# A change to a kernel

A Trainium2 kernel in Tile. Each change is traced through the code before it is run; then its result is given, and at the end why.

## The inputs

From the reference program:

~~~python
D_MODEL = 1024
BATCH = 1
SEQ = 256
DEPTH = 2
HEAD_DIM = 64
BRANCH_WIDTH = D_MODEL
N_BRANCH = 3
SSM_INNER = BRANCH_WIDTH
SSM_HEAD_DIM = 64
SSM_HEADS = SSM_INNER // SSM_HEAD_DIM
SSM_GROUPS = 4
SSM_HEADS_PER_GROUP = SSM_HEADS // SSM_GROUPS
SSM_STATE = 128
SSM_CONV_DIM = SSM_INNER + 2 * SSM_GROUPS * SSM_STATE
CONV_WIDTH = 4
SSD_CHUNK = 128
SWA_HEADS = BRANCH_WIDTH // HEAD_DIM
SWA_KV_HEADS = 4
SWA_GROUP = SWA_HEADS // SWA_KV_HEADS
SWA_WINDOW = 128
SWA_BLOCK = 128
FOX_HEADS = BRANCH_WIDTH // HEAD_DIM
FOX_BLOCK = 128
ROPE_THETA = 10000.0
NORM_EPS = 1e-6
IN_SIZES = (SSM_CONV_DIM, SSM_INNER, SSM_HEADS,
            SWA_HEADS * HEAD_DIM, SWA_KV_HEADS * HEAD_DIM, SWA_KV_HEADS * HEAD_DIM, BRANCH_WIDTH,
            FOX_HEADS * HEAD_DIM, FOX_HEADS * HEAD_DIM, FOX_HEADS * HEAD_DIM, FOX_HEADS, BRANCH_WIDTH,
            N_BRANCH * D_MODEL)
N_IN = sum(IN_SIZES)
DEPTH_2 = 1
MEM_LEN = 256
SSM_WIDTH = 512
SSM_GROUP = 16
SSM_STATE_2 = 64
def setup_inputs(seed=0):
    out = dict(first_inputs(seed))
    for name, value in second_inputs(seed + 1).items():
        if name != "x":
            out[name + "_2"] = value
    return out
def setup_inputs(seed=0):
    import zlib
    import numpy as np
    out = dict(_drawn_inputs(seed))
    spreads = {}
    factors = {'sinks': 3.731,
     'g_mem_2': 8.0,
     'lam_re_2': 64.0,
     'log_dt_2': 173.504,
     'c_im_2': 28.816,
     'g_q_2': 26.126,
     'g_k_2': 35.378,
     'g_qm_2': 6.594,
     'g_km_2': 7.961,
     'b_group_2': 52.976,
     'b_expert_2': 36.951,
     'lam_im_2': 8.0,
     'b_re_2': 8.0,
     'b_im_2': 8.0,
     'c_re_2': 8.0,
     'w_glu_2': 4.385,
     'g_ffn_2': 6.909}
    for name, (base, spread) in spreads.items():
        noise = np.random.default_rng([zlib.crc32(name.encode()), seed]).standard_normal(out[name].shape)
        drawn = base * np.exp(spread * noise) if base else spread * noise
        out[name] = __import__('jax').numpy.asarray(drawn.astype(out[name].dtype))
    for name, factor in factors.items():
        out[name] = (out[name] * factor).astype(out[name].dtype)
    return out
~~~

## The kernel

This version passes the check below. Parts that the changes do not touch are left out, as marked.

~~~python
import math
from contextlib import ExitStack, contextmanager
import numpy as np
import concourse.bass as bass
import concourse.tile as tile
from concourse import mybir
from concourse._compat import with_exitstack
import concourse._compat as _compat
def _warn_once_fixed(msg, *args, **kwargs):
    kwargs.pop("level", None)
_compat.warn_once_per_call_stack = _warn_once_fixed
_compat.log.warn_once_per_call_stack = _warn_once_fixed
# ... lines 13 to 25 left out
RAWX, RAWE = 4, 2
HP = 60
# ... lines 28 to 41 left out
def host_consts():
# ... lines 43 to 56 left out
    inv = np.float32(10000.0) ** (-np.arange(0, 64, 2, dtype=np.float32) / np.float32(64))
    ang = (pos[:, None] * inv[None, :]).astype(np.float32)
    c["rope"] = np.stack([np.cos(ang), np.sin(ang)]).astype(np.float32)
    inv2 = (1.0 / (np.float32(10000.0) ** (np.arange(0, 64, 2, dtype=np.float32) / np.float32(64)))).astype(np.float32)
    c["inv"] = inv2[None, :]
# ... lines 62 to 74 left out
    OFF2[_n] = _o
    _o += _s
# ... lines 77 to 93 stand in the diff
"""
TWO_PI = 6.283185
def bcast_rows(ap, n, p=128):
    return bass.AP(tensor=ap.tensor, offset=ap.offset, ap=[[0, p], [1, n]])
@with_exitstack
def tile_model(ctx: ExitStack, tc: tile.TileContext, I: dict, out: bass.AP):
    nc = tc.nc
    V, S, G, T = nc.vector, nc.scalar, nc.gpsimd, nc.tensor
    const = ctx.enter_context(tc.tile_pool(name="const", bufs=1))
# ... lines 103 to 109 stand in the diff
    lay = phase.enter_context(ExitStack())
    lc = lay.enter_context(tc.tile_pool(name="lc", bufs=1))
    common = {"th", "P", "PT", "cva", "cvt", "rstd", "rstd3", "ss", "nm", "es", "lsum"}
    def wtile(shape, dt, name, bufs=2):
        return (scope[0] if name in common else scope[-1]).tile(shape, dt, name=name, bufs=bufs)
    @contextmanager
    def scoped(name):
        with tc.tile_pool(name=name, bufs=2) as p:
            scope.append(p)
            yield
            scope.pop()
    def mm(o, l, r, start, stop):
        T.matmul(o, l, r, start=start, stop=stop)
# ... lines 123 to 125 left out
    with tc.high_priority(100000):
        nc.sync.dma_start(x[:, 0], I["x"][0, 0:128, :])
        nc.sync.dma_start(row0, bcast_rows(I["norm_w"][0], 1024))
# ... lines 129 to 144 left out
        masks = wtile([128, 3, 128], F32, name="th")
# ... lines 146 to 156 left out
    raws = [lambda: wp.tile([128, 2, 512], F32, name="wraw", bufs=RAW)]
    halves = [(lambda: wp.tile([128, 2, 512], F32R, name="whi", bufs=WHI),
               lambda: wp.tile([128, 2, 512], F32R, name="wlo", bufs=WLO))]
    wcount, scount, share, knob = [0], [0], [SH1], [0]
# ... lines 161 to 173 left out
    def wsplit(raw, n):
        scount[0] += 1
        hi, lo = (f() for f in halves[scount[0] % len(halves)])
# ... lines 177 to 180 left out
    def packed(ps, raw, xT):
        hi, lo = (w.rearrange("p a (b n) -> p (a b) n", b=4) for w in wsplit(raw, 512))
# ... lines 183 to 187 left out
    def proj_tok(xT, src, c0, n, evict, KT=8):
        hv = wload(src, c0, n, KT)
        ps = [psum.tile([128, 512], F32, name="proj", bufs=3) for _ in range(2)]
        for i, (hi, lo) in enumerate(hv):
# ... lines 192 to 202 left out
    def proj_fm(xT, src, c0, n, evict, KT=8):
        for b0 in range(0, n // 128, 2):
            ps = [psum.tile([128, 512], F32, name="proj", bufs=3) for _ in range(2)]
            for k0 in range(0, KT, 4):
                hi, lo = (w.rearrange("p a (b n) -> p (a b) n", n=256)
                          for w in wpiece4(src, k0, c0 + b0 * 128))
                xh, xl = xT[k0 // 4]
                for b in range(2):
                    cs = slice(b * 128, b * 128 + 128)
# ... lines 212 to 223 left out
    def proj_plain(xf, src, c0, n, evict, KT=8):
        ps = [psum.tile([128, 512], F32, name="proj", bufs=3) for _ in range(2)]
        for k0 in range(0, KT, 2):
# ... lines 227 to 237 left out
    def unit(claim=False, dt=F32):
        u = act.tile([128, 1024], dt, name="u", bufs=16)
        if claim:
            G.memset(u[:, 0:1].bitcast(F32), 0.0)
        return u
# ... lines 243 to 245 left out
        hi, lo = half
        tt = slice(t * 128, t * 128 + 128)
        ps = psum.tile([128, 4, 128], F32, name="tp", bufs=2)
# ... lines 249 to 262 left out
        S.activation(dst, xt, AF.Square, accum_out=ss)
        r = rstd_of(ss, 1, 1024)
        V.scalar_tensor_tensor(dst, xt, r[:, 0:1], w_ap, op0=OP.mult, op1=OP.mult)
    def load_row(ap, n, name="rowb", bufs=1):
        w = (const.tile if name == "rowb" else wtile)([128, n], F32, name=name, bufs=bufs)
        nc.sync.dma_start(w, bcast_rows(ap, n))
        return w
# ... lines 270 to 280 left out
        th = wtile([128, 512], F32, name="th")
        S.activation(th, ps, AF.Tanh, scale=0.5)
        V.scalar_tensor_tensor(th, th, 1.0, ps, op0=OP.add, op1=OP.mult)
# ... lines 284 to 291 left out
    def attn_heads(heads, scores, vsrc, pv, pcol, nS, l_out, sink=None, masks=None):
        nb = nS // 128
        nh = len(heads)
        sc = psum.tile([128, 512], F32, name="sc", bufs=2)
# ... lines 296 to 314 left out
        tp = psum.tile([128, 4, 128], F32, name="tp", bufs=2)
# ... lines 316 to 323 left out
    def head_norm(dst, pv, lsum, f=0.5, nh=8):
# ... lines 325 to 327 left out
    def layer(l):
# ... lines 329 to 356 left out
            dps = psum.tile([128, 512], F32, name="proj", bufs=3)
# ... lines 358 to 379 left out
            tp = psum.tile([128, 4, 128], F32, name="tp", bufs=2)
# ... lines 381 to 388 left out
            cw = wtile([128, 5, 16], F32, name="cw", bufs=1)
# ... lines 390 to 393 left out
            tp = psum.tile([128, 4, 128], F32, name="tp", bufs=2)
# ... lines 395 to 421 left out
            pv = psum.tile([128, 512], F32, name="pv", bufs=1)
# ... lines 423 to 454 left out
                tp = psum.tile([128, 4, 128], F32, name="tp", bufs=2)
# ... lines 456 to 461 left out
        def a_ssd(c, t):
# ... lines 463 to 465 left out
                    ps = psum.tile([128, 512], F32, name="sc", bufs=2)
# ... lines 467 to 471 left out
            pv = psum.tile([128, 512], F32, name="pv", bufs=1)
            nh = 4 // (t + 1)
            for h0 in range(8 * c, 8 * c + 8, nh):
                ps = psum.tile([128, 512], F32, name="sc", bufs=2)
# ... lines 476 to 487 left out
                E = G if knob[0] and (h0 // nh) % knob[0] == knob[0] - 1 else V
# ... lines 489 to 500 left out
            sq = wtile([128, 512], F32, name="th")
# ... lines 502 to 518 left out
        def rope(dst, src, t, nh):
# ... lines 520 to 522 left out
            u = wtile([128, 512], F32, name="th")
            uv = u[:, :nh * 32].rearrange("p (h d) -> p h d", h=nh)
            E = G if knob[0] else V
# ... lines 526 to 531 left out
        def b_rope(t):
# ... lines 533 to 540 left out
            qr = unit()
# ... lines 542 to 546 left out
                tp = psum.tile([128, 4, 128], F32, name="tp", bufs=2)
# ... lines 548 to 550 left out
            tp = psum.tile([128, 4, 128], F32, name="tp", bufs=2)
# ... lines 552 to 560 left out
            pv = psum.tile([128, 512], F32, name="pv", bufs=1)
# ... lines 562 to 575 left out
        def z(i, c):
# ... lines 577 to 581 left out
            proj_tok(xT, W, OFF1["abc"[i] + "z"] + 512 * c, 512, lambda t, ps: mul_silu2(y[:, t], ps))
# ... lines 583 to 586 left out
        def gate(i, c):
            gb = load_row(I["gate_bias"][l, i, 512 * c:512 * c + 512], 512, name="gb", bufs=2)
# ... lines 589 to 592 left out
            proj_tok(xT, W, OFF1["gates"] + 1024 * i + 512 * c, 512, ev_g)
        def pr(i, c):
            if "m" not in Q:
                Q["m"] = merged_tiles()
            cs, gt, first = slice(512 * c, 512 * c + 512), gts[i, c], ("m", c) not in Q
            E = G if knob[0] else V
            Q["m", c] = True
            def ev_p(t, ps):
                m = Q["m"][t][:, cs]
                if first:
                    V.scalar_tensor_tensor(m, gt[:, t], 1.0, ps, op0=OP.add, op1=OP.mult)
                else:
                    V.scalar_tensor_tensor(gt[:, t], gt[:, t], 1.0, ps, op0=OP.add, op1=OP.mult)
# ... lines 606 to 612 stand in the diff
        for t in range(2):
            for c in range(2):
                tsplit(merged[t][:, 512 * c:512 * c + 512], t, pair[c], scale=0.5)
        return pair
    def layer_out(l, pair):
        for c in range(2):
            cs = slice(512 * c, 512 * c + 512)
# ... lines 620 to 632 stand in the diff
        V.tensor_scalar(nn, nn, -MAGIC, None, op0=OP.add)
        c1 = 6.28125
        c2 = float(np.float32(round((2 * math.pi - c1) * 2 ** 21) / 2 ** 21))
        c3 = 2 * math.pi - c1 - c2
# ... lines 637 to 658 stand in the diff
        V.tensor_scalar(ph, p, MAGIC, -MAGIC, op0=OP.add, op1=OP.add)
        V.tensor_sub(p, p, ph)
# ... lines 661 to 667 stand in the diff
        w = unit()
        n = w[:, 0:512]
        av, bv = arg[:, 0:512], w[:, 512:1024]
        full = [128, 2, 16, 16]
        tb = tsm[:, :, None, :].to_broadcast(full)
        def times(dst, src):
            V.tensor_tensor(dst.rearrange("p (k j t) -> p k j t", k=2, j=16), tb,
                            src[:, None, :, None].to_broadcast(full), op=OP.mult)
# ... lines 676 to 679 left out
        times(bv, pl)
        V.tensor_add(av, av, bv)
# ... lines 682 to 697 stand in the diff
        V.scalar_tensor_tensor(dst, t1, -0.693359375, dst, op0=OP.mult, op1=OP.add)
        V.scalar_tensor_tensor(dst, t1, 2.12194440e-4, dst, op0=OP.mult, op1=OP.add)
        V.tensor_scalar(t1, t1, -127.0, 127.0, op0=OP.max, op1=OP.min)
        V.tensor_scalar(t3, t1, 127.0, 8388608.0, op0=OP.add, op1=OP.mult)
        V.tensor_scalar(t2, dst, 1.0 / 5040, None, op0=OP.mult)
        for k in (720, 120, 24, 6, 2, 1):
# ... lines 704 to 718 stand in the diff
        V.reciprocal(dt, dt)
        V.tensor_mul(t1, n_re, lam[:, 0])
        V.tensor_mul(t2, n_im, lam[:, 1])
        V.tensor_add(t1, t1, t2)
        V.tensor_mul(f[:, 0], t1, dt)
        V.tensor_mul(t1, n_im, lam[:, 0])
        V.tensor_mul(t2, n_re, lam[:, 1])
# ... lines 726 to 754 stand in the diff
            bbf = self.bb.rearrange("p i c n -> p (i c n)")
            for a in range(2):
                ps_ = slice(64 * a, 64 * a + 64)
                for c, op in ((0, OP.subtract), (1, OP.add)):
                    base = bbf[ps_, 128 * c + 16 * a:128 * c + 16 * a + 16]
# ... lines 760 to 773 stand in the diff
            for c in range(2):
                T.transpose(tp[:, c, :], z[:, c].rearrange("p a d -> p (a d)"), ident)
# ... lines 776 to 787 stand in the diff
                               ap=[list(base.ap[0]), [stride, 2], [0, 16], [1, 16]])
            tu = unit()
            tw, tx = tu[:, 0:512], tu[:, 512:1024]
            v4 = lambda t: t.rearrange("p (c a b) -> p c a b", c=2, a=16)
            ca, sa = (cs[:, k + 256 + 16 * j:k + 272 + 16 * j][:, None, :, None].to_broadcast(full)
                      for k in (256, 848))
# ... lines 794 to 799 stand in the diff
            for c in range(2):
                mm(bu[:, 256 * c:256 * c + 256], self.bT[q][:, 2 * i + c, :], self.u[:, q, :], True, True)
            w, h = unit(), unit()
            A, B = w[:, 0:512], w[:, 512:1024]
            v2 = lambda t: t.rearrange("p (c s) -> p c s", c=2)
            hr, hi, m = h[:, 0:256], h[:, 256:512], h[:, 512:1024]
            V.tensor_tensor(v2(A), v2(bu), ct, op=OP.mult)
            V.tensor_tensor(v2(B), v2(bu), st, op=OP.mult)
            F.tensor_add(hr, A[:, 0:256], B[:, 256:512])
            F.tensor_sub(hi, A[:, 256:512], B[:, 0:256])
            rb = self.r[:, j:j + 1].to_broadcast([128, 256])
            V.tensor_tensor_scan(m[:, 0:256], rb, hr, 0.0, op0=OP.mult, op1=OP.add)
            V.tensor_tensor_scan(m[:, 256:512], rb, hi, 0.0, op0=OP.mult, op1=OP.add)
            V.tensor_tensor(v2(A), v2(m), ct, op=OP.mult)
            V.tensor_tensor(v2(B), v2(m), st, op=OP.mult)
            o = self.h[q][i // 2][:, 512 * (i % 2):512 * (i % 2) + 512]
            E.tensor_sub(o[:, 0:256], A[:, 0:256], B[:, 256:512])
            E.tensor_add(o[:, 256:512], B[:, 0:256], A[:, 256:512])
        def end(self, q):
# ... lines 819 to 826 stand in the diff
            V.tensor_mul(t, y, y)
            V.tensor_scalar(t, t, 0.044715, 1.0, op0=OP.mult, op1=OP.add)
# ... lines 829 to 831 left out
        def glu(self):
            out_ = unit().rearrange("p (q s) -> p q s", q=4)
            raw = [raw_piece(I["w_glu_2"][0], 0, 512, k0) for k0 in (0, 2)]
            for b0 in (0, 2):
                ps = [psum.tile([128, 512], F32, name="proj", bufs=3) for _ in range(2)]
                for b in range(2):
                    cs = slice(128 * (b0 + b), 128 * (b0 + b) + 128)
                    for K in range(4):
                        mm(ps[b][:, :256], raw[K // 2][:, K % 2, cs], self.u[:, K, :], K == 0, K == 3)
                for b in range(2):
                    th = wtile([128, 256], F32, name="cva")
                    S.activation(th, ps[b][:, :256], AF.Tanh, scale=0.25)
                    V.scalar_tensor_tensor(out_[:, b0 + b, :], th, 1.0, self.u[:, b0 + b, :], op0=OP.add, op1=OP.mult)
            return out_
    def rms_heads(src, nh, hd, grow, dst):
        sq = wtile([128, 512], F32, name="th")
# ... lines 848 to 857 left out
        else:
            S.activation(sq[:, :n], src, AF.Square)
            V.tensor_reduce(ss[:, :nh], sq[:, :n].rearrange("p (h d) -> p h d", h=nh), axis=AX.X, op=OP.add)
            rs = rstd_of(ss[:, :nh], nh, hd)
# ... lines 862 to 868 stand in the diff
        V.tensor_mul(dst[:, :, 0:32], x1, c)
        V.tensor_mul(uv, x2, s)
        V.tensor_sub(dst[:, :, 0:32], dst[:, :, 0:32], uv)
        V.tensor_mul(dst[:, :, 32:64], x2, c)
        V.tensor_mul(uv, x1, s)
        V.tensor_add(dst[:, :, 32:64], dst[:, :, 32:64], uv)
    def unit_row(ap):
        w = unit()
        nc.sync.dma_start(w, bcast_rows(ap, 1024))
# ... lines 878 to 890 left out
    def mem_kv(pair):
        kmT = unit().rearrange("p (j s) -> p j s", j=4)
        vm = unit().rearrange("p (t d) -> p t d", t=2)
        gk = load_row(I["g_km_2"][0], 128, name="gkm", bufs=1)
        def ev(t, ps):
            k = wtile([128, 512], F32, name="P")
            rms_heads(ps, 4, 128, gk, k)
            tp = psum.tile([128, 4, 128], F32, name="tp", bufs=2)
            for j in range(4):
                T.transpose(tp[:, j, :], k[:, j * 128:j * 128 + 128], ident)
            S.copy(kmT[:, :, t * 128:t * 128 + 128], tp)
        proj_tok(pair, I["w_mem_kv_2"][0], 0, 512, ev)
        proj_tok(pair, I["w_mem_kv_2"][0], 512, 512, lambda t, ps: S.copy(vm[:, t], ps))
        return kmT, vm
    def final_norm(wb):
        for t in range(2):
# ... lines 907 to 909 left out
            r = rstd_of(ss, 1, 1024)
# ... lines 911 to 917 stand in the diff
            if pair is not None:
                wf = load_row(I["final_norm_w"], 1024)
# ... lines 920 to 931 stand in the diff
                final_norm(wf)
        def normed():
            nonlocal xT, xf
            xf = [unit().rearrange("p (k s) -> p k s", k=4) for _ in range(2)]
            xT = normT(x, None, wm, xf)
        def memory_kv():
            nonlocal kmT, vm
            kmT, vm = mem_kv(mpair)
        def inputs():
            nonlocal u_fm
            u_fm = unit().rearrange("p (q s) -> p q s", q=4)
            proj_fm(xT, W, OFF2["u"], 512, lambda b, ps: S.copy(u_fm[:, b, :], ps))
            s5.start(u_fm)
        gq = load_row(I["g_q_2"][0], 64, name="gq", bufs=1)
        V.tensor_scalar(gq, gq, 0.125, None, op0=OP.mult)
        gk = load_row(I["g_k_2"][0], 64, name="gk", bufs=1)
        gqm = load_row(I["g_qm_2"][0], 128, name="gqm", bufs=1)
# ... lines 949 to 951 left out
        qr, qT, iT, kT, vk = [], None, None, None, ()
        vd = wtile([128, 2, 64], F32, name="vd", bufs=1)
        wi = wtile([128, 2, 4], F32, name="wi", bufs=1)
        def ev_kv(t, ps):
# ... lines 956 to 977 stand in the diff
            iT = unit().rearrange("p (j s) -> p j s", j=4)
            kT = unit().rearrange("p (j s) -> p j s", j=4)
            G.memset(kT, 0.0)
            proj_tok(xT, W, OFF2["k"], 452, ev_kv)
            for t in range(2):
                tt = slice(t * 128, t * 128 + 128)
                tp = psum.tile([128, 4, 128], F32, name="tp", bufs=2)
                for j in range(4):
                    T.transpose(tp[:, j, :], qr[t][:, 512 + j * 128:640 + j * 128], ident)
                S.copy(iT[:, 0:2, tt], tp[:, 0:2, :])
# ... lines 988 to 990 left out
        def queries():
            nonlocal qT
            qT = unit().rearrange("p (j s) -> p j s", j=4)
            proj_tok(xT, W, OFF2["q"], 512, ev_q)
            for t in range(2):
                tp = psum.tile([128, 4, 128], F32, name="tp", bufs=2)
                for j in range(4):
                    T.transpose(tp[:, j, :], qr[t][:, j * 128:j * 128 + 128], ident)
                S.copy(qT[:, :, t * 128:t * 128 + 128], tp)
        def positions():
            nonlocal vk
# ... lines 1002 to 1004 left out
            pq = wtile([128, 2], mybir.dt.int32, name="pos_i", bufs=1)
# ... lines 1006 to 1017 left out
            vk = kh, kl, valid, isc, qf
# ... lines 1019 to 1024 left out
                ps = psum.tile([128, 512], F32, name="sc", bufs=2)
# ... lines 1026 to 1053 left out
            pv = psum.tile([128, 512], F32, name="pv", bufs=1)
# ... lines 1055 to 1063 left out
        def mem_q():
# ... lines 1065 to 1068 left out
                tp = psum.tile([128, 4, 128], F32, name="tp", bufs=2)
# ... lines 1070 to 1078 left out
            pv = psum.tile([128, 512], F32, name="pv", bufs=1)
# ... lines 1080 to 1087 left out
        def gate(i, c):
            R["gate", i, c] = gt = unit().rearrange("p (t d) -> p t d", t=2)
            (proj_plain if i == 0 else proj_tok)(xf if i == 0 else xT, W, OFF2["gates"] + 1024 * i + 512 * c, 512,
                                                 lambda t, ps: S.activation(gt[:, t], ps, AF.Tanh, scale=0.5))
        def up(i, c):
            name, w = (("ssm", "w_up_ssm_2"), ("dsa", "w_up_dsa_2"), ("mem", "w_up_mem_2"))[i]
            gt = R["gate", i, c]
# ... lines 1095 to 1098 left out
            def ev_p(t, ps):
# ... lines 1100 to 1105 left out
                else:
                    V.scalar_tensor_tensor(gt[:, t], gt[:, t], 1.0, ps, op0=OP.add, op1=OP.mult)
                    (G if i == 1 else V).tensor_add(merged[t][:, cs_], merged[t][:, cs_], gt[:, t])
            (proj_plain if i == 0 else proj_tok)([R[name]], I[w][0], 512 * c, 512, ev_p, KT=4)
        def glu():
            R["ssm"] = s5.glu()
        def ahead(n):
            for _ in range(n):
# ... lines 1114 to 1120 stand in the diff
        merged = R["merged"]
# ... lines 1122 to 1129 left out
    extra, turns, last, fetched, slots, firsts = [], [0], [], [], [], []
    flat = lambda w: w.rearrange("p a n -> p (a n)")
    kinds = dict(w=lambda: flat(wp.tile([128, 2, 512], F32, name="wraw", bufs=RAW)),
                 h=lambda: flat(wp.tile([128, 2, 512], F32, name="whi", bufs=WHI)),
                 l=lambda: flat(wp.tile([128, 2, 512], F32, name="wlo", bufs=WLO)),
# ... lines 1135 to 1141 stand in the diff
        turns[0] += 1
        if n < len(RING):
            w = kinds[RING[n]]()
            slots.append(w)
# ... lines 1146 to 1152 left out
    def fetch():
        nme, e, i = pieces[len(last)]
        with tc.high_priority(HPM):
# ... lines 1156 to 1175 left out
        V.tensor_reduce(mx, v, axis=AX.X, op=OP.max)
# ... lines 1177 to 1179 left out
        V.tensor_reduce(cm, oh, axis=AX.X, op=OP.max)
# ... lines 1181 to 1199 left out
    def moe(router):
# ... lines 1201 to 1205 left out
        V.tensor_scalar(ones, upper_f, 0.0, 1.0, op0=OP.mult, op1=OP.add)
# ... lines 1207 to 1220 left out
        R_ = lambda n, name: wtile([128, 2, n], F32, name=name, bufs=1)
        b_ = lambda v, n: v[:, :, None].to_broadcast([128, 2, n])
        with tc.high_priority(HPR):
            for c in range(2):
                for t in range(2):
                    cs = slice(512 * c, 512 * c + 512)
                    tsplit(x[:, t, cs], t, pair[c])
                    sq = wtile([128, 512], F32, name="th")
                    S.activation(sq, x[:, t, cs], AF.Square, accum_out=ss[:, t, c:c + 1])
            ps = psum.tile([128, 512], F32, name="proj", bufs=3)
# ... lines 1231 to 1237 left out
            lgT = wtile([128, 512], F32, name="th")[:, 0:256]
# ... lines 1239 to 1242 left out
            tp = psum.tile([128, 4, 128], F32, name="tp", bufs=2)
            lg = wtile([128, 2, 36], F32, name="lg", bufs=1)
            for c in range(2):
                for t in range(2):
                    cs = slice(512 * c, 512 * c + 512)
# ... lines 1248 to 1256 left out
            mg, gate = (wtile([128, 2], F32, name=f"g{i}", bufs=1) for i in range(2))
# ... lines 1258 to 1270 left out
            pc = psum.tile([128, 512], F32, name="proj", bufs=3)
# ... lines 1272 to 1308 left out
            tp = psum.tile([128, 4, 128], F32, name="tp", bufs=2).rearrange("p (k a) s -> p k (a s)", k=2)
# ... lines 1310 to 1318 left out
                tp = psum.tile([128, 4, 128], F32, name="tp", bufs=2)
# ... lines 1320 to 1335 left out
            pg, pu = (psum.tile([128, 512], F32, name="proj", bufs=3) for _ in range(2))
# ... lines 1337 to 1348 left out
            hid = wtile([128, 512], F32, name="th")
# ... lines 1350 to 1353 left out
            tp = psum.tile([128, 4, 128], F32, name="tp", bufs=2)
# ... lines 1355 to 1361 left out
            po = [psum.tile([128, 512], F32, name="sc", bufs=2) for _ in range(2)]
# ... lines 1363 to 1372 left out
        def scatter(ys, c):
            cs = slice(512 * c, 512 * c + 512)
            for t in range(2):
                ps = psum.tile([128, 512], F32, name="pv", bufs=1) if t == 0 else \
                    psum.tile([128, 4, 128], F32, name="tp", bufs=2).rearrange("p a s -> p (a s)")
# ... lines 1378 to 1381 left out
        def store():
            for c in range(2):
                for t in range(2):
                    cs = slice(512 * c, 512 * c + 512)
                    nc.sync.dma_start(out[0, t * 128:(t + 1) * 128, cs], x[:, t, cs])
        xg, ohv = [], onehot(0)
        firsts.extend(unit(True) for _ in range(FIRST))
# ... lines 1389 to 1420 left out
        V.tensor_reduce(om, tm, axis=AX.X, op=OP.max)
        V.tensor_scalar(om, om, float(CAP), None, op0=OP.is_gt)
# ... lines 1423 to 1426 left out
        with tc.If(flag > 0):
# ... lines 1428 to 1433 left out
            turn, mine = wtile([128, 1], F32, name="turn", bufs=1), R_(32, "mine")
            V.memset(turn, 0.0)
            cw = wtile([128, 2], F32, name="cwo", bufs=1)
            xa = [unit().rearrange("p (k s) -> p k s", k=4) for _ in range(2)]
            for k in range(8):
                tp = psum.tile([128, 4, 128], F32, name="tp", bufs=2)
# ... lines 1440 to 1444 left out
            with tc.For_i(0, 32) as e:
# ... lines 1446 to 1450 left out
                for t in range(2):
                    ts = slice(128 * t, 128 * t + 128)
                    pg, pu = (psum.tile([128, 512], F32, name="proj", bufs=3) for _ in range(2))
                    for ps, nme in ((pg, "w_gate_2"), (pu, "w_up_2")):
                        for i in range(4):
# ... lines 1456 to 1458 left out
                            for j in range(2):
                                k = 2 * i + j
                                mm(ps, xa[k // 4][:, k % 4, ts], w[:, 512 * j:512 * j + 512], k == 0, k == 7)
                    hid = wtile([128, 512], F32, name="th")
                    S.activation(hid, pg, AF.Silu, scale=c3[:, t, 0, 2:3])
                    V.scalar_tensor_tensor(hid, hid, cw[:, t:t + 1], pu, op0=OP.mult, op1=OP.mult)
                    hT = wtile([128, 4, 128], F32, name="hT", bufs=1)
                    tp = psum.tile([128, 4, 128], F32, name="tp", bufs=2)
# ... lines 1467 to 1469 left out
                    S.copy(hT, tp)
                    po = [psum.tile([128, 512], F32, name="sc", bufs=2) for _ in range(2)]
                    for k in range(4):
                        w = ring()
                        nc.sync.dma_start(w, at("w_down_2").rearrange("(p k) n -> p k n", k=4)[:, k])
                        for c in range(2):
                            mm(po[c], hT[:, k], w[:, 512 * c:512 * c + 512], k == 0, k == 3)
                    for c in range(2):
                        cs = slice(512 * c, 512 * c + 512)
                        V.tensor_add(x[:, t, cs], x[:, t, cs], po[c])
            store()
    def run_moe(router):
        phase.close()
# ... lines 1483 to 1492 stand in the diff
    run_moe(router)
_INS = ["x", "norm_w", "w_in", "conv_w", "conv_b", "dt_bias", "a_log", "d_skip", "ssm_norm_w", "sinks", "f_bias",
        "gate_bias", "w_proj", "w_out", "final_norm_w", "mem_2", "positions_2", "g_mix_2", "g_mem_2", "w_in_2",
        "lam_re_2", "lam_im_2", "log_dt_2", "b_re_2", "b_im_2", "c_re_2", "c_im_2", "d_skip_2", "w_glu_2", "g_q_2",
# ... lines 1497 to 1515 left out
~~~

## The check

Each version is built for the chip and then run in the instruction-level simulator with its race detector on. The run must end, and the outputs must be finite and agree with the reference within bounds. A version can fail by a data race, a semaphore race, a deadlock, NaN or inf, wrong values, a read of memory that it has not written, or a refusal by the build. The simulator fills memory that was never written with NaN and refuses most reads of bytes that still belong to an earlier tile. Tile gives a tile its slot at its first write; tiles of one tag take their slots in the order in which the code first writes them, while other ready work may be reordered; a deadlock over slots is found when the kernel is built.

## Change 1, to the kernel above

~~~diff
--- before.py
+++ after.py
@@ -77,17 +77,17 @@
 MAGIC = 12582912.0
 OWN = ("b", "as_", "br", "p")
 ORDER1 = ["""
-dt cq,1 cw cv,1 ax,0/6 cv,0 cq,0/3 ck,0 bk ck,1/6 ca,0,0 ca,1,0 ad,0 ax,1 ax,2 ca,1,1 g,2,1/6 ax,3/3 as_,0,0/0
-z,2,1/0 ca,0,1 g,2,0/3 ad,1 bq,0/0 as_,0,1/3 z,2,0/0 p,2,0/1 bq,1/0 as_,1,0/2 as_,1,1/2 br,0/1 p,2,1/0 z,0,1/6
-br,1/1 ba,1,0 ba,0,0 ba,0,1 g,0,1 g,1,0/3 z,0,0/6 g,1,1 z,1,0/2 ba,1,1 g,0,0/2 p,0,0/0 z,1,1/4 p,0,1 p,1,0/0
-p,1,1/1
+dt cq,1 cw sa cv,1 sp cl ax,0/6 mat,0 cv,0 mat,1 cq,0/3 mat,2 ck,0 mat,3 bk ck,1/6 turn,0 ca,0,0 turn,1 ca,1,0
+turn,2 ad,0 ax,1 turn,3 ax,2 ca,1,1 g,2,1/6 ax,3/3 as_,0,0/0 z,2,1/0 ca,0,1 g,2,0/3 ad,1 bq,0/0 as_,0,1/3 z,2,0/0
+p,2,0/1 bq,1/0 as_,1,0/2 as_,1,1/2 br,0/1 p,2,1/0 z,0,1/6 br,1/1 ba,1,0 ba,0,0 ba,0,1 g,0,1 g,1,0/3 z,0,0/6 g,1,1
+z,1,0/2 ba,1,1 g,0,0/2 p,0,0/0 z,1,1/4 p,0,1 p,1,0/0 p,1,1/1
 """, """
-cw cv,1 dt cq,1/6 ck,0 cq,0 ck,1 cv,0/2 bq,0/3 g,2,0 ax,1/2 g,2,1/6 ca,0,0 ca,1,0 bq,1 ca,0,1 ax,2/0 ax,0 z,2,0
-ax,3 ad,0 ca,1,1 ad,1 as_,0,0/1 as_,0,1/3 z,2,1 as_,1,0 g,1,0/3 bk/3 br,0 br,1/1 as_,1,1 z,0,0 ba,0,0 p,2,1/0
-z,0,1/6 ba,0,1 p,2,0/1 ba,1,0 g,0,1/3 ba,1,1 z,1,1/4 z,1,0/2 g,1,1 g,0,0 p,0,1/0 p,0,0 p,1,0/1 p,1,1/1
+cw cv,1 dt cq,1/6 ck,0 cq,0 ck,1 cv,0/2 bq,0/3 g,2,0 ax,1/2 g,2,1/6 ca,0,0 ca,1,0 bq,1 ca,0,1 ax,2/0 ax,0 z,2,0 ax,3
+ad,0 ca,1,1 ad,1 as_,0,0/1 as_,0,1/3 z,2,1 as_,1,0 g,1,0/3 bk/3 br,0 br,1/1 as_,1,1 z,0,0 ba,0,0 p,2,1/0 z,0,1/6
+ba,0,1 p,2,0/1 ba,1,0 g,0,1/3 ba,1,1 z,1,1/4 z,1,0/2 g,1,1 g,0,0 p,0,1/0 p,0,0 p,1,0/1 p,1,1/1
 """]
 ORDER2 = """
-ahead,2 mn sa sp lo wm nt kv prep,0 u/6 b,0,1/1 keys/6 vk mem_q sel,0 queries/3 mem,0 b,0,0/3 gate,2,1/6 mem,1 b,0,3/1
+ahead,2 mn sp lo wm nt kv prep,0 u/6 b,0,1/1 keys/6 vk mem_q sel,0 queries/3 mem,0 b,0,0/3 gate,2,1/6 mem,1 b,0,3/1
 gate,2,0/0 prep,1 up,2,0 up,2,1/0 b,1,0 sel,1 b,0,2/0 b,1,1/1 end,0 dsa,0 dsa,1 gate,1,1/0 b,1,2/2 b,1,3/1
 prep,2 gate,1,0 up,1,0/6 up,1,1/3 b,2,0 end,1 prep,3 b,2,2/2 b,3,0 b,3,2 b,2,1/1 b,2,3/1 gate,0,1 gate,0,0
 b,3,1/1 end,2 b,3,3/0 end,3 glu/2 up,0,1/2 up,0,0/2 ahead,6
@@ -103,7 +103,10 @@
     wp = ctx.enter_context(tc.tile_pool(name="wp", bufs=2))
     psum = ctx.enter_context(tc.tile_pool(name="psum", bufs=1, space=PS))
     act = ctx.enter_context(tc.tile_pool(name="act", bufs=1))
-    early = ctx.enter_context(tc.tile_pool(name="early", bufs=1, side="right"))
+    dram = ctx.enter_context(tc.tile_pool(name="dram", bufs=1, space=bass.MemoryType.DRAM))
+    made = ExitStack()
+    sp = made.enter_context(tc.tile_pool(name="s5", bufs=1, side="right"))
+    early = []
     phase = ctx.enter_context(ExitStack())
     wk = phase.enter_context(tc.tile_pool(name="wk", bufs=2))
     scope = [wk]
@@ -606,7 +609,7 @@
                     E.tensor_add(m, m, gt[:, t])
             proj_tok(zp[i], I["w_proj"][l, i], 512 * c, 512, ev_p)
         steps = dict(dt=a_steps, cw=a_conv, ck=c_k, cq=c_q, cv=c_v, ca=c_att, ax=a_x, ad=a_dt, as_=a_ssd, bq=b_q, bk=b_kv, br=b_rope, ba=b_att,
-                     z=z, g=gate, p=pr)
+                     z=z, g=gate, p=pr, sa=made_.sines, sp=made_.states, cl=made_.clear, mat=made_.mat, turn=made_.turn)
         run_steps(ORDER1[l], steps, SH1)
         merged = Q["m"]
         pair = [half_pair(), half_pair()]
@@ -620,13 +623,15 @@
             proj_tok(pair, I["w_out"][l], 512 * c, 512,
                      lambda t, ps: V.tensor_add(x[:, t, cs], x[:, t, cs], ps))
     def sin_args():
-        arg = unit()[:, 0:592]
-        pi_ = wtile([128, 2], mybir.dt.int32, name="pos_i", bufs=1)
+        au = unit()
+        arg, nn, rows, inv = au[:, 0:592], au[:, 592:656], au[:, 656:784], au[:, 784:816]
+        phi = au[:, 816:864].rearrange("p (a j) -> p a j", a=3)
+        pf = au[:, 864:866]
+        pi_ = sp.tile([128, 2], mybir.dt.int32, name="pos_i", bufs=1)
         nc.sync.dma_start(pi_, I["positions_2"][0].rearrange("(t p) -> p t", p=128))
-        pf = wtile([128, 2], F32, name="pos_f", bufs=1)
         V.tensor_copy(pf, pi_)
-        inv = load_row(I["c_inv"][0], 32, name="inv", bufs=1)
-        ang, nn = arg[:, 512:576], wtile([128, 64], F32, name="angn", bufs=1)
+        nc.sync.dma_start(inv, bcast_rows(I["c_inv"][0], 32))
+        ang = arg[:, 512:576]
         V.tensor_tensor(ang.rearrange("p (t d) -> p t d", t=2), inv[:, None, :].to_broadcast([128, 2, 32]),
                         pf[:, :, None].to_broadcast([128, 2, 32]), op=OP.mult)
         V.tensor_scalar(nn, ang, 1.0 / (2 * math.pi), MAGIC, op0=OP.mult, op1=OP.add)
@@ -637,22 +642,20 @@
         for c in (c1, c2, c3):
             V.scalar_tensor_tensor(ang, nn, -c, ang, op0=OP.mult, op1=OP.add)
         V.tensor_scalar(ang, ang, 3.1415925, -3.1415925, op0=OP.min, op1=OP.max)
-        rows = wtile([128, 128], F32, name="s5rows", bufs=1)
         V.memset(rows, 0.0)
         nc.sync.dma_start(rows[0:16, :], I["lam_re_2"][0].rearrange("(j a) p -> j (a p)", a=2))
         nc.sync.dma_start(rows[32:48, :], I["lam_im_2"][0].rearrange("(j a) p -> j (a p)", a=2))
-        ld = wtile([128, 2], F32, name="s5ld", bufs=1)
+        ld = sp.tile([128, 2], F32, name="s5ld", bufs=1)
         nc.sync.dma_start(ld[64:80, :], I["log_dt_2"][0].rearrange("(j a) -> j a", a=2))
         V.tensor_copy(rows[64:80, :].rearrange("p (a n) -> p a n", a=2), ld[64:80, :, None].to_broadcast([16, 2, 64]))
         tp = psum.tile([128, 4, 128], F32, name="tp", bufs=2)
         T.transpose(tp[:, 0, :], rows, ident)
-        lam = wtile([128, 2, 16], F32, name="s5lam", bufs=1)
+        lam = sp.tile([128, 2, 16], F32, name="s5lam", bufs=1)
         V.tensor_copy(lam[:, 0], tp[:, 0, 0:16])
         V.tensor_copy(lam[:, 1], tp[:, 0, 32:48])
-        dt = wtile([128, 16], F32, name="s5dt", bufs=1)
+        dt = sp.tile([128, 16], F32, name="s5dt", bufs=1)
         V.tensor_copy(dt, tp[:, 0, 64:80])
         exp_acc(dt, dt)
-        phi = wtile([128, 3, 16], F32, name="s5phi", bufs=1)
         p, ph, pl = phi[:, 0], phi[:, 1], phi[:, 2]
         V.tensor_mul(p, lam[:, 1], dt)
         V.tensor_scalar(p, p, 1.0 / (2 * math.pi), None, op0=OP.mult)
@@ -661,7 +664,7 @@
         V.tensor_scalar(ph, p, MAGIC / 65536, -MAGIC / 65536, op0=OP.add, op1=OP.add)
         V.tensor_sub(pl, p, ph)
         V.tensor_scalar(arg[:, 576:592], p, TWO_PI, None, op0=OP.mult)
-        tsm = wtile([128, 2, 16], F32, name="tsm", bufs=1)
+        tsm = sp.tile([128, 2, 16], F32, name="tsm", bufs=1)
         for k, step in enumerate((1, 16)):
             G.iota(tsm[:, k], pattern=[[step, 16]], base=0, channel_multiplier=0,
                    allow_small_or_imprecise_dtypes=True)
@@ -682,16 +685,16 @@
         V.tensor_scalar(n, av, MAGIC, -MAGIC, op0=OP.add, op1=OP.add)
         V.tensor_sub(av, av, n)
         V.tensor_scalar(av, av, TWO_PI, None, op0=OP.mult)
-        cs = wtile([128, 1440], F32, name="cs", bufs=1)
+        cs = sp.tile([128, 1440], F32, name="cs", bufs=1)
         S.activation(cs[:, 848:1440], arg, AF.Sin)
         S.activation(cs[:, 0:256], arg[:, 0:256], AF.Sin, scale=-1.0)
         S.activation(arg, arg, AF.Abs)
         S.activation(cs[:, 256:848], arg, AF.Sin, scale=-1.0, bias=half_pi)
         return cs, lam, dt
     def exp_acc(dst, src, shape_tag="ea"):
-        t1 = wtile([128, 16], F32, name=shape_tag + "1", bufs=1)
-        t2 = wtile([128, 16], F32, name=shape_tag + "2", bufs=1)
-        t3 = wtile([128, 16], mybir.dt.int32, name=shape_tag + "3", bufs=1)
+        t1 = sp.tile([128, 16], F32, name=shape_tag + "1", bufs=1)
+        t2 = sp.tile([128, 16], F32, name=shape_tag + "2", bufs=1)
+        t3 = sp.tile([128, 16], mybir.dt.int32, name=shape_tag + "3", bufs=1)
         V.tensor_scalar(dst, src, -200.0, 200.0, op0=OP.max, op1=OP.min)
         V.tensor_scalar(t1, dst, 1.0 / math.log(2.0), MAGIC, op0=OP.mult, op1=OP.add)
         V.tensor_scalar(t1, t1, -MAGIC, None, op0=OP.add)
@@ -704,15 +707,15 @@
             V.scalar_tensor_tensor(t2, t2, 1.0 / k, dst, op0=OP.add, op1=OP.mult)
         V.scalar_tensor_tensor(dst, t2, 1.0, t3.bitcast(F32), op0=OP.add, op1=OP.mult)
     def s5_params(cs, lam, dt):
-        r = wtile([128, 16], F32, name="s5r", bufs=1)
+        r = sp.tile([128, 16], F32, name="s5r", bufs=1)
         V.tensor_mul(r, lam[:, 0], dt)
         exp_acc(r, r)
-        nt = wtile([128, 4, 16], F32, name="s5cs", bufs=1)
+        nt = sp.tile([128, 4, 16], F32, name="s5cs", bufs=1)
         n_re, n_im, t1, t2 = (nt[:, i] for i in range(4))
         V.tensor_mul(n_re, cs[:, 832:848], r)
         V.tensor_scalar(n_re, n_re, -1.0, None, op0=OP.add)
         V.tensor_mul(n_im, cs[:, 1424:1440], r)
-        f = wtile([128, 2, 16], F32, name="s5f", bufs=1)
+        f = sp.tile([128, 2, 16], F32, name="s5f", bufs=1)
         V.tensor_mul(t1, lam[:, 0], lam[:, 0])
         V.tensor_mul(t2, lam[:, 1], lam[:, 1])
         V.tensor_add(dt, t1, t2)
@@ -726,29 +729,37 @@
         V.tensor_sub(t1, t1, t2)
         V.tensor_mul(f[:, 1], t1, dt)
         return r, f
-    class S5:
-        def __init__(self, cs, r, f):
-            self.cs, self.r, self.f = cs, r, f
-            self.bT, self.h = {}, {}
-            self.pm = wtile([128, 2, 2], F32, name="s5pm", bufs=1)
+    class Made:
+        def __init__(self):
+            self.rot = [dram.tile([128, 1024], F32, name=f"rot{n}") for n in range(8)]
+            self.mats = [dram.tile([128, 2, 1024], F32, name=f"mats{n}") for n in range(4)]
+            self.misc = dram.tile([128, 144], F32, name="misc")
+        def sines(self):
+            self.par = sin_args()
+        def states(self):
+            cs = self.cs = self.par[0]
+            r, self.f = s5_params(*self.par)
+            nc.sync.dma_start(self.misc[:, 0:64], cs[:, 768:832])
+            nc.sync.dma_start(self.misc[:, 64:128], cs[:, 1360:1424])
+            nc.sync.dma_start(self.misc[:, 128:144], r)
+            self.pm = sp.tile([128, 2, 2], F32, name="s5pm", bufs=1)
             nc.sync.dma_start(self.pm.rearrange("p a b -> p (a b)"), I["c_cmask"])
-            self.dsk = wtile([128, 4], F32, name="s5d", bufs=1)
-            nc.sync.dma_start(self.dsk, I["d_skip_2"][0].rearrange("(q p) -> p q", p=128))
+        def clear(self):
             self.bb = unit().rearrange("p (i c n) -> p i c n", i=4, c=2)
             G.memset(self.bb, 0.0)
             self.cz = unit().rearrange("p (c i n) -> p c i n", c=2, i=4)
             G.memset(self.cz, 0.0)
-        def start(self, u_fm):
-            self.u = u_fm
-        def prep(self, q):
-            bs = wtile([128, 2, 4, 16], F32, name="s5b")
-            cr = wtile([128, 2, 64], F32, name="s5c")
+        def mat(self, q):
+            u = unit()
+            bs = u[:, 0:128].rearrange("p (c i h) -> p c i h", c=2, i=4)
+            cr = u[:, 128:256].rearrange("p (c d) -> p c d", c=2)
+            tb = u[:, 256:512].rearrange("p (c n) -> p c n", c=4)
+            z = u[:, 512:768].rearrange("p (c a d) -> p c a d", c=2, a=2)
             for c, (b_, c_) in enumerate((("b_re_2", "c_re_2"), ("b_im_2", "c_im_2"))):
                 nc.sync.dma_start(bs[:, c], I[b_][0].rearrange("(j a) p h -> (a p) j h", a=2)[:, 4 * q:4 * q + 4])
                 nc.sync.dma_start(cr[:, c], I[c_][0].rearrange("g h p -> (g h) p")[128 * q:128 * q + 128, :])
             fr = self.f[:, 0, 4 * q:4 * q + 4, None].to_broadcast([128, 4, 16])
             fi = self.f[:, 1, 4 * q:4 * q + 4, None].to_broadcast([128, 4, 16])
-            tb = wtile([128, 4, 64], F32, name="s5t", bufs=1)
             tbv = tb.rearrange("p c (i h) -> p c i h", i=4)
             for k, (c, ff) in enumerate(((0, fr), (1, fi), (1, fr), (0, fi))):
                 V.tensor_tensor(tbv[:, k], bs[:, c], ff, op=OP.mult)
@@ -760,14 +771,14 @@
                     dst = bass.AP(tensor=base.tensor, offset=base.offset,
                                   ap=[list(base.ap[0]), [288, 4], [1, 16]])
                     V.tensor_tensor(dst, tbv[ps_, 2 * c], tbv[ps_, 2 * c + 1], op=op)
-            bT = self.bT[q] = unit().rearrange("p (k n) -> p k n", k=8)
+            bT = unit()
             bb8 = self.bb.rearrange("p i c n -> p (i c) n")
             for k0 in (0, 4):
                 tp = psum.tile([128, 4, 128], F32, name="tp", bufs=2)
                 for k in range(4):
                     T.transpose(tp[:, k, :], bb8[:, k0 + k, :], ident)
-                S.copy(bT[:, k0:k0 + 4, :], tp)
-            z = wtile([128, 2, 2, 64], F32, name="s5z", bufs=1)
+                S.copy(bT[:, 128 * k0:128 * k0 + 512].rearrange("p (k n) -> p k n", k=4), tp)
+            nc.sync.dma_start(self.mats[q][:, 0], bT)
             V.tensor_tensor(z, cr[:, :, None, :].to_broadcast([128, 2, 2, 64]),
                             self.pm[:, :, :, None].to_broadcast([128, 2, 2, 64]), op=OP.mult)
             tp = psum.tile([128, 4, 128], F32, name="tp", bufs=2)
@@ -776,12 +787,10 @@
             czf = self.cz.rearrange("p c i n -> p (c i n)")
             dst = bass.AP(tensor=czf.tensor, offset=czf.offset, ap=[list(czf.ap[0]), [512, 2], [160, 4], [1, 32]])
             S.copy(dst, tp[:, 0:2, :].rearrange("p c (i n) -> p c i n", i=4))
-            self.h[q] = [unit() for _ in range(2)]
-        def block(self, q, i):
-            j = 4 * q + i
-            E, F = (G if knob[0] & m else V for m in (1, 2))
+            nc.sync.dma_start(self.mats[q][:, 1], czf)
+        def turn(self, j):
+            cs = self.cs
             full = [128, 2, 16, 16]
-            cs = self.cs
             def pairs(k0, stride):
                 base = cs[:, k0 + 16 * j:k0 + 16 * j + 16]
                 return bass.AP(tensor=base.tensor, offset=base.offset,
@@ -794,6 +803,33 @@
             G.tensor_tensor(v4(tw), pairs(256, 592), ca, op=OP.mult)
             G.tensor_tensor(v4(tx), pairs(0, 256), sa, op=OP.mult)
             G.tensor_tensor(tw, tw, tx, op=OP.add)
+            nc.sync.dma_start(self.rot[j // 2][:, 512 * (j % 2):512 * (j % 2) + 512], tw)
+    class S5:
+        def __init__(self):
+            self.bT, self.cz, self.rot, self.h = {}, {}, {}, {}
+            self.rr = wtile([128, 144], F32, name="s5m", bufs=1)
+            nc.sync.dma_start(self.rr, made_.misc)
+            self.rope, self.r = self.rr[:, 0:128], self.rr[:, 128:144]
+            self.dsk = wtile([128, 4], F32, name="s5d", bufs=1)
+            nc.sync.dma_start(self.dsk, I["d_skip_2"][0].rearrange("(q p) -> p q", p=128))
+        def start(self, u_fm):
+            self.u = u_fm
+        def prep(self, q):
+            with tc.high_priority(HP):
+                b, c = unit(), unit()
+                nc.sync.dma_start(b, made_.mats[q][:, 0])
+                nc.sync.dma_start(c, made_.mats[q][:, 1])
+            self.bT[q] = b.rearrange("p (k n) -> p k n", k=8)
+            self.cz[q] = c.rearrange("p (c i n) -> p c i n", c=2, i=4)
+            self.h[q] = [unit() for _ in range(2)]
+        def block(self, q, i):
+            j = 4 * q + i
+            E, F = (G if knob[0] & m else V for m in (1, 2))
+            if j // 2 not in self.rot:
+                with tc.high_priority(HP):
+                    self.rot[j // 2] = unit()
+                    nc.sync.dma_start(self.rot[j // 2], made_.rot[j // 2])
+            tw = self.rot[j // 2][:, 512 * (j % 2):512 * (j % 2) + 512]
             two = [128, 2, 256]
             ct, st = tw[:, None, 0:256].to_broadcast(two), tw[:, None, 256:512].to_broadcast(two)
             bu = psum.tile([128, 512], F32, name="sc", bufs=2)
@@ -819,8 +855,8 @@
             ps = psum.tile([128, 512], F32, name="pv", bufs=1)
             for i in range(4):
                 o = self.h[q][i // 2][:, 512 * (i % 2):512 * (i % 2) + 512]
-                mm(ps[:, 0:256], self.cz[:, 0, i, :], o[:, 0:256], i == 0, False)
-                mm(ps[:, 0:256], self.cz[:, 1, i, :], o[:, 256:512], False, i == 3)
+                mm(ps[:, 0:256], self.cz[q][:, 0, i, :], o[:, 0:256], i == 0, False)
+                mm(ps[:, 0:256], self.cz[q][:, 1, i, :], o[:, 256:512], False, i == 3)
             y = self.u[:, q, :]
             V.scalar_tensor_tensor(y, y, self.dsk[:, q:q + 1], ps[:, 0:256], op0=OP.mult, op1=OP.add)
             t = wtile([128, 256], F32, name="cva")
@@ -862,7 +898,7 @@
             V.tensor_tensor(dv, sv, rs[:, :nh, None].to_broadcast([128, nh, hd]), op=OP.mult)
         V.tensor_tensor(dv, dv, grow[:, None, :].to_broadcast([128, nh, hd]), op=OP.mult)
     def rope2(dst, src, cs, t, nh):
-        c, s = (cs[:, k + 512 + 32 * t:k + 544 + 32 * t][:, None, :].to_broadcast([128, nh, 32]) for k in (256, 848))
+        c, s = (cs[:, k + 32 * t:k + 32 * t + 32][:, None, :].to_broadcast([128, nh, 32]) for k in (0, 64))
         x1, x2 = src[:, :, 0:32], src[:, :, 32:64]
         u = wtile([128, 512], F32, name="th")
         uv = u[:, :nh * 32].rearrange("p (h d) -> p h d", h=nh)
@@ -911,7 +947,7 @@
             V.scalar_tensor_tensor(x[:, t], x[:, t], r[:, 0:1], wb, op0=OP.mult, op1=OP.mult)
     def block2(pair=None):
         W = I["w_in_2"][0]
-        mpair = xT = xf = kmT = vm = u_fm = s5 = wm = wf = par = None
+        mpair = xT = xf = kmT = vm = u_fm = s5 = wm = wf = None
         def memory_norm():
             nonlocal mpair, wf
             mpair = mem_norm()
@@ -920,12 +956,9 @@
         def norm_weights():
             nonlocal wm
             wm = unit_row(I["g_mix_2"][0])
-        def sines():
-            nonlocal par
-            par = sin_args()
         def states():
             nonlocal s5
-            s5 = S5(par[0], *s5_params(*par))
+            s5 = S5()
         def finish_layer():
             if pair is not None:
                 layer_out(1, pair)
@@ -956,22 +989,22 @@
             kn = wtile([128, 64], F32, name="kn")
             rms_heads(ps[:, 0:64], 1, 64, gk, kn)
             kk = qr[t][:, 768:896].rearrange("p (a d) -> p a d", a=2)
-            rope2(kk[:, 0:1], kn[:, None, :], par[0], t, 1)
+            rope2(kk[:, 0:1], kn[:, None, :], s5.rope, t, 1)
             V.tensor_copy(kk[:, 1], kk[:, 0])
             S.copy(vd[:, t], ps[:, 64:128])
             qn = wtile([128, 256], F32, name="cva")
             S.mul(qn, ps[:, 128:384], 0.125)
-            rope2(qr[t][:, 512:768].rearrange("p (h d) -> p h d", h=4), qn.rearrange("p (h d) -> p h d", h=4), par[0], t, 4)
+            rope2(qr[t][:, 512:768].rearrange("p (h d) -> p h d", h=4), qn.rearrange("p (h d) -> p h d", h=4), s5.rope, t, 4)
             kin = wtile([128, 64], F32, name="kn")
             S.copy(kin, ps[:, 384:448])
             kk = qr[t][:, 896:1024].rearrange("p (a d) -> p a d", a=2)
-            rope2(kk[:, 0:1], kin[:, None, :], par[0], t, 1)
+            rope2(kk[:, 0:1], kin[:, None, :], s5.rope, t, 1)
             V.tensor_copy(kk[:, 1], kk[:, 0])
             S.mul(wi[:, t], ps[:, 448:452], 0.5)
         def ev_q(t, ps):
             qn = wtile([128, 512], F32, name="P")
             rms_heads(ps, 8, 64, gq, qn)
-            rope2(qr[t][:, 0:512].rearrange("p (h d) -> p h d", h=8), qn.rearrange("p (h d) -> p h d", h=8), par[0], t, 8)
+            rope2(qr[t][:, 0:512].rearrange("p (h d) -> p h d", h=8), qn.rearrange("p (h d) -> p h d", h=8), s5.rope, t, 8)
         def keys():
             nonlocal iT, kT
             qr.extend(unit() for _ in range(2))
@@ -1114,7 +1147,7 @@
                 fetch()
         steps = dict(keys=keys, queries=queries, mem_q=mem_q, mem=memory, sel=select, dsa=dsa, gate=gate, up=up, glu=glu,
                      vk=positions, ahead=ahead,
-                     mn=memory_norm, wm=norm_weights, sa=sines, sp=states, lo=finish_layer, nt=normed, kv=memory_kv,
+                     mn=memory_norm, wm=norm_weights, sp=states, lo=finish_layer, nt=normed, kv=memory_kv,
                      u=inputs, **{n: lambda *a, n=n: getattr(s5, n)(*a) for n in ("prep", "block", "end")})
         steps["b"] = steps.pop("block")
         run_steps(ORDER2, steps, SH2)
@@ -1135,7 +1168,7 @@
                  T=lambda: flat(act.tile([128, 4, 256], F32, name="Thi", bufs=4)),
                  t=lambda: flat(act.tile([128, 4, 256], F32, name="Tlo", bufs=4)),
                  x=lambda: extra[0].tile([128, 1024], F32, name="wx", bufs=RAWX),
-                 e=lambda: early.tile([128, 1024], F32, name="we", bufs=RAWE),
+                 e=lambda: early[0].tile([128, 1024], F32, name="we", bufs=RAWE),
                  b=lambda: const.tile([128, 1024], F32, name="rowb", bufs=1), u=unit)
     def ring():
         n = turns[0]
@@ -1483,10 +1516,13 @@
         scope[:] = [ctx.enter_context(tc.tile_pool(name="moe", bufs=2))]
         extra.append(ctx.enter_context(tc.tile_pool(name="wx", bufs=1)))
         moe(router)
+    made_ = Made()
     with scoped("b1"):
         layer_out(0, layer(0))
         pair = layer(1)
     lay.close()
+    made.close()
+    early.append(ctx.enter_context(tc.tile_pool(name="early", bufs=1, side="right")))
     with scoped("b2"):
         block2(pair)
         router = router_weights()
~~~

### Trace

**Step 1, the hunks in order.**
1. ORDER1[0] gains `sa`, `sp`, `cl`, `mat,0..3` and `turn,0` to `turn,3`. ORDER1[1] is only rewrapped. ORDER2 loses `sa`.
2. New pool `dram`; pool `s5` on the right side, closed by `made`; `early` becomes a list.
3. The layer's steps table gains five `made_` methods.
4. `sin_args`: `arg, nn, rows, inv, phi, pf` become slices of one unit; the rest move to `sp`.
5. `exp_acc` and `s5_params`: tiles move to `sp`.
6. `Made`: eight `rot`, four `mats` and one `misc` DRAM tiles; `sines`, `states`, `clear`, `mat`, `turn`.
7. `S5` reloads from those DRAM tiles; `cz` becomes per q.
8. `rope2` indices change; its callers pass `s5.rope`.
9. block2 loses `sines`.
10. The ring's `e` kind uses `early[0]`; at the end `made_` is created, `made` is closed and `early` is opened.

**Step 2, the packed unit of sin_args.** Do the slices overlap? `arg` is 0:592, `nn` 592:656, `rows` 656:784 (128 columns), `inv` 784:816, `phi` 816:864 (3 × 16), `pf` 864:866. They are disjoint and end below 1024. `V.memset(rows, 0.0)` covers every partition before the three partial fills and the transpose. `ld[64:80]` is written by its DMA and read over those same rows. `V.tensor_copy(pf, pi_)` and the DMA into `inv` come before the product that reads both. Columns 0:512 of `arg` are filled by `times` in part through left-out lines 676 to 679, which the change does not touch.

**Step 3, the right-hand space.** Does `s5` need more room than `early` gave up? In bytes per partition: `cs` 5760, `nt` 256, `lam`, `tsm` and `f` 128 each, `dt` and `r` 64 each, three `ea` tiles 64 each, and `pos_i`, `s5ld`, `pm` 32 each with padding. That is 6816. `early` holds 2 × 4096 = 8192. Since `made.close()` stands before the line that opens `early`, the two do not coexist, so the right side does not grow.

**Step 4, the misc round trip.** Sender: `cs[:, 768:832]` to 0:64, `cs[:, 1360:1424]` to 64:128, `r` to 128:144. The old rope read 256+512+32t = 768+32t and 848+512+32t = 1360+32t. The new one reads 0+32t and 64+32t. For t = 0 and 1 these are the same values. All 144 columns are written in `states` (step `sp` in ORDER1[0]), before `nc.sync.dma_start(self.rr, made_.misc)` in block2. The Trainium skill's DMA page warns that two DMAs on one queue are not ordered and that the completion semaphore is the order to rely on. Here both ends are pool tiles, so Tile's dependency tracking supplies that wait.

**Step 5, mats.** `mat,0` to `mat,3` each store `bT` (1024 columns) into `[:, 0]` and `czf` into `[:, 1]`. So all four tiles are fully written before `prep(q)` reads them for q = 0..3. Within `mat`, `bs` is 0:128, `cr` 128:256, `tb` 256:512, `z` 512:768, without overlap. `bb` and `cz` are rewritten for each q at the same diagonal places (strides 288 and 160). The writes of q+1 after the reading transposes (`bb`) and the reading store (`cz`) of q are a tracked write-after-read. `end` now reads `self.cz[q]`, which `prep` set.

**Step 6, who writes rot?** The only store is in `turn`: `nc.sync.dma_start(self.rot[j // 2][:, 512 * (j % 2):512 * (j % 2) + 512], tw)`. Does one call cover more than one j? The whole body is printed: `pairs` takes `cs[:, k0 + 16 * j:k0 + 16 * j + 16]`, `ca, sa` take `k + 256 + 16 * j`, `full = [128, 2, 16, 16]` gives 512 columns, and one store follows. There is no loop over j.

The calls, by hand:
- `turn,0`: rot[0], columns 0:512.
- `turn,1`: rot[0], columns 512:1024.
- `turn,2`: rot[1], columns 0:512.
- `turn,3`: rot[1], columns 512:1024.

ORDER1[0] holds no other `turn` token in its four lines, ORDER1[1] holds none, and ORDER2's steps table has no such key. `run_steps` is left out. In the passing code it turns `b,0,1` into `block(0, 1)`, which fits one token making one call.

**Step 7, who reads rot?** `block(q, i)` sets j = 4q + i and loads rot[j // 2].
- First: `b,0,1` gives j = 1, rot[0], written in full.
- `b,0,3` gives j = 3, rot[1], written in full.
- Middle: `b,1,0` gives j = 4, rot[2]. The load `nc.sync.dma_start(self.rot[j // 2], made_.rot[j // 2])` takes all 1024 columns of a DRAM tile that no instruction writes.
- Last: `b,3,3` gives j = 15, rot[7], likewise unwritten.

Six of the eight tiles, rot[2] to rot[7], are read without a writer. No schedule can mend this, as the store does not exist. Before the change every `block` computed its own `tw` from `cs`, so all sixteen were made. This is the finding.

**Step 8, what the bad bytes would do.** Unwritten DRAM holds NaN in this simulator. `ct` and `st` would carry it through `V.tensor_tensor(v2(A), v2(bu), ct, op=OP.mult)` into the scan, `h`, `y` and the output. The unwritten read comes before any such result.

**Step 9, unit slots.** Could the new units deadlock layer 0's sixteen slots? `bb` and `cz` stay live from `cl` to `mat,3`, and `sa`, `mat` and `turn` each add short-lived ones. The layer's own count stands in left-out lines, so no total can be formed and nothing is claimed.

**Step 10, engines.** `turn` keeps its GpSimd ops on SBUF only; the PSUM evacuations in `mat` stay on ScalarE (`S.copy`). No GpSimd instruction gains a PSUM operand.

**Step 11, weighing.** The missing `turn,4` to `turn,15` is certain on every schedule, while the slot question is only possible. The forecast is a read of never-written DRAM, met first at rot[2] for `b,1,0`. NaN in the outputs would be its later form, and a builder complaint about a tile with no writer would have the same root.

Verdict before the run: it reads memory that it has not written, or goes out of bounds (chance of passing: 4 in 100).

### Result

The version deadlocked.

~~~text
DeadlockException: Deadlock detected!
Tile wraw_11397 (needed by I-11398, InstDMACopy from kernel.py::224) is waiting for a slot of tag 'wraw' (without tag= or offset=, a tile's tag is its name) of pool 'wp' (bufs=5); all of that tag's slots are held by wraw_11306, wraw_11312, wraw_11318, wraw_11324, wraw_11395.
Tile proj_11305 (needed by I-11310, InstMatmult from kernel.py::125) is waiting for a slot of tag 'proj' (without tag= or offset=, a tile's tag is its name) of pool 'psum' (bufs=3); all of that tag's slots are held by proj_11275, proj_11276, proj_11304.
Tile sc_11259 (needed by I-11260, InstMatmult from kernel.py::125) is waiting for a slot of tag 'sc' (without tag= or offset=, a tile's tag is its name) of pool 'psum' (bufs=2); all of that tag's slots are held by sc_11229, sc_11244.
Tile pv_11378 (needed by I-11379, InstMatmult from kernel.py::125) is waiting for a slot of tag 'pv' (without tag= or offset=, a tile's tag is its name) of pool 'psum' (bufs=1); all of that tag's slots are held by pv_11347.
Tile u_11232 (needed by I-11234, InstTensorTensor from kernel.py::842) is waiting for a slot of tag 'u' (without tag= or offset=, a tile's tag is its name) of pool 'act' (bufs=16); all of that tag's slots are held by u_10498, u_10499, u_10987, u_10988, u_10991, u_10992, u_11154, u_11187, u_11188, u_11191, u_11193, u_11210, u_11227, u_9322, u_9323, u_9580.
If the tiles on a line above must be live at the same time, raise bufs= for their tag or give some of them another tag.
  line 1548, in kernel: with _tile.TileContext(nc, schedule_with_timeline_sim=True) as tc:
~~~

## Trying a fix

Tag 'u' is exhausted: `u_11232`, awaited at kernel.py::842, is `w` of `b,3,2`; the other waits likely follow. Recounting ids, `u_11154`, `u_11193`, `u_11210`, `u_11227` are rot[4] to rot[7], each loaded whole and kept for a partner block (`b,2,1`, `b,2,3`, `b,3,1`, `b,3,3`) behind the wait. `prep,2` holds four, `prep,3` three; five older units, likely xf, u_fm and merged, make 16. `self.rot[j // 2] = unit()` set this off. Without it, 13 persistent units plus `w` and `h` make 15. The repair must give each block only its half, in its own tag; reordering would disturb the whole schedule. Step 6's missing stores remain: four `turn` tokens write four of sixteen j, so each must make four.

~~~diff
--- before.py
+++ after.py
@@ -789,5 +789,8 @@
             S.copy(dst, tp[:, 0:2, :].rearrange("p c (i n) -> p c i n", i=4))
             nc.sync.dma_start(self.mats[q][:, 1], czf)
-        def turn(self, j):
+        def turn(self, q):
+            for j in range(4 * q, 4 * q + 4):
+                self.twist(j)
+        def twist(self, j):
             cs = self.cs
             full = [128, 2, 16, 16]
@@ -807,5 +810,5 @@
     class S5:
         def __init__(self):
-            self.bT, self.cz, self.rot, self.h = {}, {}, {}, {}
+            self.bT, self.cz, self.h = {}, {}, {}
             self.rr = wtile([128, 144], F32, name="s5m", bufs=1)
             nc.sync.dma_start(self.rr, made_.misc)
@@ -826,9 +829,7 @@
             j = 4 * q + i
             E, F = (G if knob[0] & m else V for m in (1, 2))
-            if j // 2 not in self.rot:
-                with tc.high_priority(HP):
-                    self.rot[j // 2] = unit()
-                    nc.sync.dma_start(self.rot[j // 2], made_.rot[j // 2])
-            tw = self.rot[j // 2][:, 512 * (j % 2):512 * (j % 2) + 512]
+            tw = wtile([128, 512], F32, name="s5rot")
+            with tc.high_priority(HP):
+                nc.sync.dma_start(tw, made_.rot[j // 2][:, 512 * (j % 2):512 * (j % 2) + 512])
             two = [128, 2, 256]
             ct, st = tw[:, None, 0:256].to_broadcast(two), tw[:, None, 256:512].to_broadcast(two)
~~~

No rotation outlives its block, so the 'u' demand at `b,3,2` falls to 15. The new tag takes 2 × 2048 bytes per partition in `b2`, below the more than 10 KiB that `cs`, `s5b`, `s5c`, `s5t`, `s5z` and `s5rows` left there. Four calls per token fill all eight rot tiles and reuse one short-lived unit each in layer 0, where one such unit already fitted. A slot or value fault behind the deadlock remains possible, but passing is likelier. Chance of passing: 77 in 100.

The patched version passed the check.

The run confirms that the patched version builds and agrees with the reference; it was not run on a chip. The patch cures the fault. It gives up sharing one load between two blocks and bunches sixteen turns into four tokens. "must give each block only its half" is too strong: lifetimes or tags could change otherwise, and separate `turn` tokens would also fill `rot`. Neither the slot repair nor the repair of the turns was run alone. The names of the five older units and the free layer 0 unit rest partly on left-out lines.

## Why change 1 failed

Tile gives slots of one tag in the code order of first writes. When every slot is held and each holder's last reader depends on a first write of the tag that is the waiting one or comes later in code, no holder can release. Here the partner blocks `b,2,1`, `b,2,3`, `b,3,1` and `b,3,3`, which read the four kept rotations last, each need scratch units after the `w` of `b,3,2`. Before the change each block made its rotation in `tu`, a unit that ended with that block, from `cs`, which stood in its own tag, so no rotation waited for a partner.

On a chip. The build stops while the instructions are being ordered, so no program exists and nothing reaches a chip.

The trace in hindsight. Step 9 asked the right question of the wrong phase: "Could the new units deadlock layer 0's sixteen slots?" It never counted block2, where ORDER2 prints `b,2,0 end,1 prep,3 b,2,2/2 b,3,0 b,3,2` ahead of `b,2,1`, `b,2,3`, `b,3,1` and `b,3,3`.

Step 7 followed rot[2] to its reader but not to how long its unit lives. Step 11 ranked the unwritten DRAM first, although a slot deadlock stops the build before any read is simulated.

The missing turns of steps 6 and 7 are a separate fault by the printed orders. No run showed it alone; the patched version supplies all sixteen turns.

To carry over. When a change caches reloaded data in units of a shared tag, walk the step order that uses them and count the live tiles at the step where most are half-used, including the new block's own scratch. Do this for every phase that draws on the tag, and rank a build-time slot cycle ahead of any fault that only a run can meet.
